# A change to a kernel

A Trainium2 kernel in raw Bass. Each change is traced through the code before it is run; then its result is given, and at the end why.

## The inputs

From the reference program:

~~~python
D_MODEL = 1024
BATCH = 1
SEQ = 256
DEPTH = 2
GRID_W = 64
CTX_LEN = 256
EPS = 1e-6
ROPE_THETA = 10000.0
Q_BLOCK = 128
FOURIER_WIDTH = D_MODEL // 4
FOURIER_GROUPS = 4
FOURIER_GROUP_DIM = FOURIER_WIDTH // FOURIER_GROUPS
DIFF_WIDTH = D_MODEL - FOURIER_WIDTH
DIFF_HEAD_DIM = 64
DIFF_V_DIM = 2 * DIFF_HEAD_DIM
DIFF_HEADS = DIFF_WIDTH // DIFF_V_DIM
IN_WIDTH_EVEN = 3 * DIFF_WIDTH + FOURIER_WIDTH
ATTN_SCALE = DIFF_HEAD_DIM ** -0.5
LAMBDA_STD = 0.1
CONV_WIDTH = 31
D_FF = -(-8 * D_MODEL // (3 * 256)) * 256
HEAD_DIM = 64
CONV_CH = 256
CONV_WIDTH_2 = 3
HGRN_HEADS = 4
HGRN_DK = 64
HGRN_DV = 64
HGRN_QK = HGRN_HEADS * HGRN_DK
HGRN_WIDTH = HGRN_HEADS * HGRN_DV
CHUNK = 64
FOX_HEADS = 8
FOX_WIDTH = FOX_HEADS * HEAD_DIM
MIX_WIDTH = CONV_CH + HGRN_WIDTH + FOX_WIDTH
MIX_IN_SIZES = (CONV_CH, CONV_CH, CONV_CH,
                HGRN_QK, HGRN_QK, HGRN_WIDTH, HGRN_WIDTH,
                FOX_WIDTH, FOX_WIDTH, FOX_WIDTH, FOX_HEADS)
D_FF_2 = 2816
def setup_inputs(seed=0):
    out = dict(first_inputs(seed))
    for name, value in second_inputs(seed + 1).items():
        if name != "x":
            out[name + "_2"] = value
    return out
def setup_inputs(seed=0):
    import zlib
    import numpy as np
    out = dict(_drawn_inputs(seed))
    spreads = {}
    factors = {'ev_lambda_q2': 8.0,
     'od_pw1_b': 6.774,
     'od_dw_b': 3.988,
     'od_ln_b': 5.133,
     'od_pw2_b': 3.319,
     'ffn1_norm_2': 3.728,
     'hgrn_out_gain_2': 7.802,
     'fox_q_gain_2': 8.0,
     'fox_k_gain_2': 8.0,
     'ffn2_norm_2': 5.632}
    for name, (base, spread) in spreads.items():
        noise = np.random.default_rng([zlib.crc32(name.encode()), seed]).standard_normal(out[name].shape)
        drawn = base * np.exp(spread * noise) if base else spread * noise
        out[name] = __import__('jax').numpy.asarray(drawn.astype(out[name].dtype))
    for name, factor in factors.items():
        out[name] = (out[name] * factor).astype(out[name].dtype)
    return out
~~~

## The kernel

This version passes the check below. Parts that the changes do not touch are left out, as marked.

~~~python
from contextlib import ExitStack
import numpy as np
import concourse.bass as bass
from concourse import mybir
F32 = mybir.dt.float32
F32R = mybir.dt.float32r
U8 = mybir.dt.uint8
ALU = mybir.AluOpType
ACT = mybir.ActivationFunctionType
AX = mybir.AxisListType
P = 128
D = 1024
KD = D // P
T = 2
# ... lines 15 to 17 left out
NC = KF // 2
HALF = 256
CH = 2 * HALF
SLAB = 2048
RING = 4
# ... lines 23 to 25 left out
GRID_W, ROPE_THETA, HD = 64, 10000.0, 64
# ... lines 27 to 31 left out
PERIOD = 160
FREQ = PERIOD // 2 + 1
# ... lines 34 to 73 left out
    def up(self, name, key=0, step=1):
        assert (name, key) not in self.table, (name, key)
        shared = SEMAPHORE.get(name, name)
        self.n[shared] = self.n.get(shared, 0) + step
        self.table[name, key] = self.n[shared]
        return self.sem(name), step
    def at(self, name, key=0):
        return self.sem(name), 1 if self.known is None else self.known[name, key]
# ... lines 82 to 84 left out
    slabs, first, dense = [], {}, []
# ... lines 86 to 94 left out
    def add(parts, split=True):
# ... lines 96 to 113 left out
        first[name] = len(dense)
# ... lines 115 to 130 left out
        first[name] = len(dense)
# ... lines 132 to 138 left out
    for half in range(2):
# ... lines 140 to 144 left out
        for half in range(2):
# ... lines 146 to 149 left out
        for half in range(2):
            in_slab(c, half)
    ada(0, 4, 0)
    for half in range(2):
# ... lines 154 to 198 left out
DOWNS = [(4, 0), (NC, 1), (4, 0), (NC, 1), (NC, None), (4, None), (NC, None), (NC, None), (4, None), (NC, None)]
# ... lines 200 to 213 left out
def program(nc, A, out, known):
    ctx = ExitStack()
    with ctx:
        counts = Counts(nc, ctx, known)
        up, at = counts.up, counts.at
# ... lines 219 to 227 left out
        hi = [place(f"hi{r}", [P, SLAB], F32R) for r in range(RING)]
        lo = [place(f"lo{r}", [P, SLAB], F32R) for r in range(RING)]
        X = place("X", [P, T, D])
        scr_at = used_bytes[0]
        XTh = place("XTh", [P, KD, S], F32R)
        XTl = place("XTl", [P, KD, S], F32R)
# ... lines 234 to 243 left out
        COLS = place("COLS", [P, A["cols"].shape[1]])
# ... lines 245 to 261 left out
        bank = [ctx.enter_context(nc.psum_tensor(f"bank{b}", [P, 512], F32)) for b in range(8)]
        acc = [[bank[4 + 2 * t + n] for n in range(2)] for t in range(T)]
        tok = [slice(t * P, (t + 1) * P) for t in range(T)]
# ... lines 265 to 287 left out
        UR = tile_at("UR", [P, T, D], ht_at + 8192)
# ... lines 289 to 295 left out
        FWD = tile_at("FWD", [P, T, T, 2, FREQ], cst_at)
# ... lines 297 to 338 left out
        slabs, first, dense = weight_slabs(A)
# ... lines 340 to 352 left out
        def tensor_engine(pe):
            def ready(d):
                pe.wait_ge(*at("hi", d))
                pe.wait_ge(*at("lo", d))
                return d % RING
            def three(dst, xh, xl, wh, wl, start, stop):
                pe.matmul(dst, xh, wh, start=start, stop=False)
                pe.matmul(dst, xh, wl, start=False, stop=False)
                return pe.matmul(dst, xl, wh, start=False, stop=stop)
            def half_chunk(d, half, groups, signal=True, between=None):
                r = ready(d)
                for k in range(4):
                    if between is not None and k == 2:
                        between()
                    kk = 4 * half + k
# ... lines 368 to 370 left out
                if signal:
                    last.then_inc(*up("used", d))
# ... lines 373 to 391 left out
            def half_gate(l, mod, h, b):
                pe.wait_ge(*at("ones"))
                pe.wait_ge(*at("ada_part", (l, mod, h, KD - 1)))
                pe.matmul(b[:, :], ONES[:, :], ROW[:, h * 512:(h + 1) * 512], start=True,
                          stop=True).then_inc(*up("gate_sum", (l, mod, h)))
            def half_turn(l, mod, h, b):
# ... lines 398 to 405 left out
                pe.wait_ge(*at("ada_part", (l, mod, h, KD - 1)))
# ... lines 407 to 417 left out
            def turn_half(mod, h):
                pe.wait_ge(*at("row", (0, mod, h)))
                for k in range(4):
                    kk = 4 * h + k
# ... lines 422 to 424 left out
            pe.wait_ge(*at("cs"))
# ... lines 426 to 450 left out
            def diff_scores(u):
# ... lines 452 to 454 left out
                for c in range(2):
                    cs = slice(c * HD, (c + 1) * HD)
# ... lines 457 to 584 left out
            def fourier_rows(t):
                r = ready(first["down0"])
                for n in range(2):
                    kk = 2 * DOWN0[0] + n
                    sh, sl = XTh[:, kk, tok[t]], XTl[:, kk, tok[t]]
                    w = [(hi[r][:, n * D + m * 512:n * D + m * 512 + 512], lo[r][:, n * D + m * 512:n * D + m * 512 + 512])
# ... lines 591 to 621 left out
            fourier_rows(1).then_inc(*up("used", first["down0"]))
            def normed_first(p):
                return p in SHIFTED or p == 3
            def turn(p, t):
# ... lines 626 to 628 left out
                elif p == 3:
# ... lines 630 to 638 left out
            def down(p, xh, xl, late, order=None, before=None, after=None):
                nslab, d = DOWNS[p][0], first[f"down{p}"]
                order = order or range(nslab)
                def products(s, t):
                    r = (d + s) % RING
                    for n in range(2):
                        kk = 2 * order[s] + n
                        sh, sl = xh[:, kk, tok[t]], xl[:, kk, tok[t]]
                        w = [(hi[r][:, n * D + m * 512:n * D + m * 512 + 512], lo[r][:, n * D + m * 512:n * D + m * 512 + 512])
# ... lines 648 to 655 left out
                for s in range(1 if p == 0 else 0, nslab - 3):
                    ready(d + s)
# ... lines 658 to 660 left out
                    products(s, 1).then_inc(*up("used", d + s))
# ... lines 662 to 665 left out
                for s in range(nslab - 3, nslab):
                    ready(d + s)
# ... lines 668 to 673 left out
                products(nslab - 3, 1).then_inc(*up("used", d + nslab - 3))
                if p < 9 and not normed_first(p):
                    turn(p, 0)
                products(nslab - 2, 1).then_inc(*up("used", d + nslab - 2))
                if normed_first(p):
                    turn(p, 0)
                products(nslab - 1, 1).then_inc(*up("used", d + nslab - 1))
            def first_chunk(p):
                d = first[f"up{p}"]
                def products(half, t):
                    r = (d + half) % RING
                    for k in range(4):
                        kk = 4 * half + k
                        last = three(bank[t][:, :], XTh[:, kk, tok[t]], XTl[:, kk, tok[t]],
                                     hi[r][:, k * CH:(k + 1) * CH], lo[r][:, k * CH:(k + 1) * CH], kk == 0, kk == KD - 1)
                    return last
                ready(d)
# ... lines 691 to 694 left out
                ready(d + 1)
# ... lines 696 to 698 left out
                products(0, 1).then_inc(*up("used", d))
                products(1, 1).then_inc(*up("used", d + 1))
            def first_chunks(p, between, after):
                d = first[f"up{p}"]
                def products(c, half, t):
                    r = (d + 2 * c + half) % RING
                    for k in range(4):
                        kk = 4 * half + k
                        last = three(bank[2 * c + t][:, :], XTh[:, kk, tok[t]], XTl[:, kk, tok[t]],
                                     hi[r][:, k * CH:(k + 1) * CH], lo[r][:, k * CH:(k + 1) * CH], kk == 0, kk == KD - 1)
# ... lines 709 to 711 left out
                for c in range(2):
                    for half in range(2):
                        ready(d + 2 * c + half)
                        products(c, half, 0)
                        if (c, half) == (1, 0):
# ... lines 717 to 720 left out
                for c in range(2):
                    products(c, 0, 1).then_inc(*up("used", d + 2 * c))
                    if c:
                        between()
                    products(c, 1, 1).then_inc(*up("used", d + 2 * c + 1))
            def x_groups(c):
                return [(bank[2 * (c % 2) + t], XTh, XTl, t) for t in range(T)]
# ... lines 728 to 764 left out
                        half_turn(l, mod, h, bank[1])
                if p in SHIFTED:
                    pe.wait_ge(*at("gate_full", (*FFN_GATE[p], 1)))
                if p == 0:
                    pe.wait_ge(*at("mods", (1, 1, 0, "full")))
                down(p + 1, HTh, HTl, late, after=ada_in_down if p == 0 else None)
            def before_w_out(s):
                pe.wait_ge(*at("o_hi", DOWN0[s]))
                pe.wait_ge(*at("o_lo", DOWN0[s]))
            def last_pair():
                pe.wait_ge(*at("diff_out", N - 1))
# ... lines 776 to 789 stand in the diff
                pe.wait_ge(*at("conv_in", 3))
                if c:
                    pe.wait_ge(*at("conv_row", (c - 1, 1)))
                pe.matmul(bank[6][:, :], INV[0:FREQ + 1, 0, :], ZR[0:FREQ + 1, c, :, :].rearrange("p o n -> p (o n)"),
                          start=True, stop=False)
                pe.wait_ge(*at("conv_zi", c))
                pe.matmul(bank[6][:, :], INV[0:FREQ, 1, :], ZI[c % 2][0:FREQ, :, :].rearrange("p o n -> p (o n)"),
                          start=False, stop=True).then_inc(*up("conv_rows", c))
            d = first["up1"]
            def taps():
                pe.wait_ge(*at("tap_in", 4))
                for cs in range(2):
                    for q in range(4):
                        rows = slice(32 * q, 32 * q + TAPS)
                        last = pe.matmul(bank[4 + q][0:FREQ, cs * HALF:(cs + 1) * HALF], TAPD[rows, cs, :], TAPW[rows, :],
                                         start=True, stop=True, tile_position=(32 * q, 0))
                last.then_inc(*up("tap_freq"))
            first_chunks(1, taps, lambda: None)
            for c in range(1, 4):
                if c == 1:
                    pe.wait_ge(*at("tap_row", 3))
# ... lines 811 to 822 stand in the diff
                for k in (2 * i, 2 * i + 1):
                    for t in range(T):
                        pe.wait_ge(*at("ln_normed", t))
                        last = pe.transpose(bank[i][:, (k % 2) * S + t * P:(k % 2) * S + (t + 1) * P],
                                            CV[:, t, k * P:(k + 1) * P], IDENT[:, :])
                last.then_inc(*up("ln_turned", i))
            def before_pw2(s):
                pe.wait_ge(*at("ln_hi", s))
                pe.wait_ge(*at("ln_lo", s))
            def gate_here():
                pe.wait_ge(*at("ln_silu", 1))
                for h in range(2):
                    half_gate(1, 2, h, bank[h])
            pe.wait_ge(*at("conv_row", (3, 1)))
            pe.wait_ge(*at("mods", (1, 4, 1, "full")))
            down(2, XTh, XTl, gate_here, before=before_pw2)
# ... lines 839 to 855 left out
            def hgrn_products(l, i, lhs, rhs, b):
                for h in range(HG_H):
                    for t in range(T):
                        part = slice((h % 2) * HD, (h % 2 + 1) * HD)
                        o = (2 * t + h // 2) * P
                        last = pe.matmul(bank[b + h % 2][:, o:o + P], lhs[part, h // 2, tok[t]],
                                         rhs[part, h // 2, tok[t]], start=True, stop=True)
                last.then_inc(*up("hg_prod", (l, i)))
            def hgrn_cross(l, b):
                for h in range(HG_H):
                    part = slice((h % 2) * HD, (h % 2 + 1) * HD)
                    o = h // 2 * P
                    last = pe.matmul(bank[b + h % 2][:, o:o + P], K1[part, h // 2, tok[0]], Q1[part, h // 2, tok[1]],
# ... lines 869 to 901 left out
            def fox_scores(l, i):
                b0 = 2 if i % 2 else 4
                places = [(t, (t + 1) * P, 0 if t else 2 * P) for t in (1, 0)]
                for t, n, o in places:
                    for x in range(2):
                        part = slice(64 * x, 64 * x + HD)
                        pe.matmul(bank[b0 + x][:, o:o + n], QKT[part, i, tok[t]], QKT[part, 4 + i, 0:n], start=(t == 1), stop=False)
# ... lines 909 to 911 left out
                for t, n, o in places:
                    for x in range(2):
                        rows, one = slice(64 * x, 64 * x + 64), 2 * i + x
# ... lines 915 to 924 left out
            def fox_values(l, i):
                for x in range(2):
# ... lines 927 to 930 left out
                    v = [UM[:, kt, c:c + HD] for kt in range(T)]
# ... lines 932 to 941 left out
            def mix(p):
# ... lines 943 to 945 left out
                for t in range(T):
                    for k in range(KD):
                        last = pe.matmul(bank[7][:, t * FOX_H:(t + 1) * FOX_H], FULL[:, k, tok[t]], WF[:, k, :],
                                         start=(k == 0), stop=(k == KD - 1))
                last.then_inc(*up("fox_z", l))
                for s in range(2, 12):
# ... lines 952 to 960 left out
                    elif s == 4:
# ... lines 962 to 965 left out
                    elif s == 6:
                        pe.wait_ge(*at("fox_c", l))
                        hgrn_level(l, 1)
                    elif s >= 7:
# ... lines 970 to 975 left out
                    elif s == 10:
# ... lines 977 to 990 left out
                r = ready(d + 12)
                def gate_columns(t):
                    for k in range(KD):
                        wh, wl = hi[r][:, k * HALF:(k + 1) * HALF], lo[r][:, k * HALF:(k + 1) * HALF]
                        last = three(bank[t][:, 0:HALF], XTh[:, k, tok[t]], XTl[:, k, tok[t]], wh, wl, k == 0, k == KD - 1)
# ... lines 996 to 1003 left out
                gate_columns(1).then_inc(*up("used", d + 12))
                e, sums = first[f"down{p + 1}"], sums_of(p + 1)
                def result(s, t, parts=(0, 1)):
                    q = ready(e + s)
                    pe.wait_ge(*at("y_hi", (l, s)))
                    pe.wait_ge(*at("y_lo", (l, s)))
                    for n in parts:
                        kk = 2 * s + n
                        sh, sl = XTh[:, kk, tok[t]], XTl[:, kk, tok[t]]
                        w = [(hi[q][:, n * D + m * 512:n * D + m * 512 + 512], lo[q][:, n * D + m * 512:n * D + m * 512 + 512])
# ... lines 1014 to 1044 left out
                result(0, 1).then_inc(*up("used", e))
# ... lines 1046 to 1052 left out
                result(1, 1, (1,)).then_inc(*up("used", e + 1))
                result(2, 1).then_inc(*up("used", e + 2))
                turn(p + 1, 0)
                result(3, 1).then_inc(*up("used", e + 3))
# ... lines 1057 to 1060 left out
        def scalar_engine(act):
            def split(d):
                if d >= len(dense):
                    return
                g, r = dense[d], d % RING
                act.wait_ge(*at(f"landed{g % RAW}", (g, 1)))
                if d >= RING:
                    act.wait_ge(*at("used", d - RING))
                act.activation(hi[r][:, :], raw[g % RAW][:, :], ACT.Copy).then_inc(*up("hi", d))
            def ada_row(h, b):
                act.wait_ge(*at("ada_turned", (0, 3, h)))
                act.wait_ge(*at("ada_used", (0, 4, 2 * h + 1)))
                act.activation(ROW[0:98, h * CH:(h + 1) * CH], b[0:98, :], ACT.Copy).then_inc(*up("row", (0, 4, h)))
            def bias_rows(l, mod):
                act.dma_start(GATE[:, int(mod == 5), :],
                              A["ada_b"][l, mod * D:(mod + 1) * D].partition_broadcast(P)).then_inc(*up(f"bias{mod}", l, 16))
# ... lines 1077 to 1079 left out
            act.dma_start(COLS[:, :], A["cols"]).then_inc(*up("cols_in", 0, 16))
# ... lines 1081 to 1085 left out
            act.activation(CS[:, :, 0:2], col("c", 2 * KD).rearrange("p (c k) -> p k c", c=2), ACT.Silu).then_inc(*up("cs"))
            junk = FULL[:, 0:4, :].rearrange("p k s -> p (k s)")
            def squares(n, src, loaded):
                act.wait_ge(*at(loaded))
                for t in range(T):
# ... lines 1091 to 1093 left out
                    act.activation(ST[:, o:o + 1], ST[:, o:o + 1], ACT.Sqrt, scale=1.0 / D,
                                   bias=col("eps", 1)).then_inc(*up("std_in", (n, t)))
# ... lines 1096 to 1118 left out
            def from_x(c):
                a, b2 = COLS5[c]
                b = bank[2] if c == 1 else bank[0]
                act.wait_ge(*(at("used", d + 2 * c + 1) if c < 2 else at("x_pass", c)))
                if c == 1:
                    act.activation(UROW[:, 0, a:a + HALF], b[:, 0:HALF], ACT.Copy)
                    last = act.activation(UROW[:, 0, b2:b2 + HALF], b[:, HALF:CH], ACT.Copy)
                else:
                    last = act.activation(UROW[:, 0, a:a + CH], b[:, :], ACT.Copy)
                last.then_inc(*up("uc_act", (c, "x")))
            def from_ctx(c):
                o = COLS5[c][0] - DW
                act.wait_ge(*at("used", d + 2 * c + 1))
                act.activation(CROW[:, 0, o:o + CH], bank[2][:, :], ACT.Copy).then_inc(*up("uc_act", (c, "c")))
# ... lines 1133 to 1174 left out
            def diff_softmax(u):
# ... lines 1176 to 1180 left out
                for c, pb in ((0, P0[j]), (1, P1[j])):
                    act.activation(pb[:, :], bank[scored[j][c]][:, :], ACT.Exp, bias=st[:, c:c + 1],
# ... lines 1183 to 1197 left out
            def pair_norm(i, n):
                ss = SS[:, :, 2 * i:2 * i + 2 * n]
                act.wait_ge(*at("diff_sq", 4 * (i + n) - 1))
                act.activation(ss, ss, ACT.Sqrt, scale=1.0 / VD, bias=col("eps", 1)).then_inc(*up("diff_std", i))
            def four(step):
# ... lines 1203 to 1206 left out
                elif step == 2:
                    act.wait_ge(*at("four_c"))
                    act.activation(ZT[:, :, :], b[:, :].rearrange("p (m s) -> p m s", m=2), ACT.Copy).then_inc(*up("four_z"))
            def o_high(i):
                k = 2 * (i % 2)
                high("o_hi", i, XTh[:, 2 * i:2 * i + 2, :], OT[:, k:k + 2, :], at("o_full", i))
# ... lines 1213 to 1242 left out
            def rows(p, t):
# ... lines 1244 to 1249 left out
                act.activation(st, st, ACT.Sqrt, scale=1.0 / D, bias=col("eps", 1)).then_inc(*up("std", (p, t)))
            def turn(p, t):
                for h in range(2):
                    ks = slice(4 * h, 4 * h + 4)
                    high("xt_hi", (p, t, h), XTh[:, ks, tok[t]], FULL[:, ks, tok[t]], at("full", (p, t, h)))
            def down(p, late, after=None):
# ... lines 1256 to 1258 left out
                for s in range(nslab - 3):
                    if late is not None and s == 0:
                        late()
                    split(d + s + RING)
# ... lines 1263 to 1267 left out
                split(d + nslab - 3 + RING)
                split(d + nslab - 2 + RING)
                if two_first(p):
                    split(d + nslab - 1 + RING)
                rows(p, 1)
            def first_chunk(p):
                d = first[f"up{p}"]
                turn(p, 1)
                if not two_first(p):
                    split(d - 1 + RING)
                if p not in SHIFTED:
# ... lines 1279 to 1282 left out
                    act.activation(ST[:, 0:T], ST[:, 0:T], ACT.Sqrt, scale=1.0 / D, bias=col("eps", 1)).then_inc(*up("std2", p))
                if p in FFNS:
                    table(ACT.Silu, (p, "silu"))
                split(d + RING)
            def ffn(p):
# ... lines 1288 to 1292 left out
                for c in range(NC):
                    if c == 0:
# ... lines 1295 to 1301 left out
                        elif p == 2:
                            act.wait_ge(*at("added", (1, 1)))
                            bias_rows(1, 5)
                    else:
                        split(d + 2 * c + RING)
                        turn_chunk(c - 1, bank[4])
                    act.wait_ge(*at("used", d + 2 * c + 1))
# ... lines 1309 to 1311 left out
                    split(d + 2 * c + 1 + RING)
# ... lines 1313 to 1319 left out
            ffn(0)
            def conv_row(c, t):
                act.wait_ge(*at("conv_rows", c))
                act.activation(CV[:, t, c * HALF:(c + 1) * HALF], bank[6][:, t * HALF:(t + 1) * HALF], ACT.Copy,
                               accum_out=LN[:, t, c:c + 1]).then_inc(*up("conv_row", (c, t)))
            d = first["up1"]
            for c in range(4):
                if c == 0:
                    first_chunk(1)
                    act.wait_ge(*at("tap_freq"))
                    for q in range(4):
# ... lines 1331 to 1337 stand in the diff
                            conv_row(c - 2, t)
# ... lines 1339 to 1344 stand in the diff
                conv_row(2, t)
            for t in range(T):
                conv_row(3, t)
            junk2 = FULL[:, 0:4, :].rearrange("p k s -> p (k s)")
            for t in range(T):
                act.wait_ge(*at("ln_mean", t))
                if t:
                    act.wait_ge(*at("ln_sq", 0))
                act.activation(junk2, CV[:, t, :], ACT.Square, bias=LN[:, t, 5:6],
                               accum_out=LN[:, t, 6:7]).then_inc(*up("ln_sq", t))
                act.wait_ge(*at("ln_sq", t))
                act.activation(LN[:, t, 7:8], LN[:, t, 6:7], ACT.Sqrt, scale=1.0 / D,
                               bias=col("eps", 1)).then_inc(*up("ln_std", t))
            table(ACT.Silu, "ln_silu")
            for i in range(4):
                act.wait_ge(*at("ln_turned", i))
                for k in (2 * i, 2 * i + 1):
                    last = act.activation(FULL[:, k, :], bank[i][:, (k % 2) * S:(k % 2 + 1) * S], ACT.Silu,
                                          scale=col("od_ln_g")[:, k:k + 1], bias=col("od_ln_b")[:, k:k + 1])
                last.then_inc(*up("ln_silu", i))
                high("ln_hi", i, XTh[:, 2 * i:2 * i + 2, :], FULL[:, 2 * i:2 * i + 2, :], at("ln_silu", i))
# ... lines 1366 to 1381 left out
            def fox_softmax(l, i):
                b0 = 2 if i % 2 else 4
                act.wait_ge(*at("fox_low", (l, i)))
                for x in range(2):
                    if i >= 2:
                        act.wait_ge(*at("fox_pturned", (l, i - 2, x)))
                    for t in (1, 0):
                        n, o = (t + 1) * P, 0 if t else 2 * P
                        last = act.activation(FP[i % 2][x][:, o:o + n], bank[b0 + x][:, o:o + n], ACT.Exp,
                                              bias=fox_stat(i, 3 * x + (0 if t else 2), 1), accum_out=fox_stat(i, 6 + 2 * x + t, 1))
# ... lines 1392 to 1407 left out
            def mix(p):
                l, d = MIXES[p], first[f"up{p}"]
                def rows_of(c):
                    act.wait_ge(*at("used", d + 2 * c + 1))
# ... lines 1412 to 1475 left out
                act.wait_ge(*at("used", d + 12))
# ... lines 1477 to 1480 left out
                high("y_hi", (l, 0), XTh[:, 0:2, :], CBT[:, :, :], at("c3_out", l))
# ... lines 1482 to 1495 left out
                high("y_hi", (l, 1), XTh[:, 2:4, :], bank[4][:, :].rearrange("p (k s) -> p k s", k=2), at("y_turned", (l, 1)))
# ... lines 1497 to 1501 left out
                high("y_hi", (l, 2), XTh[:, 4:6, :], bank[2][:, :].rearrange("p (k s) -> p k s", k=2), at("y_turned", (l, 2)))
                split(d + 16)
                fox_values(l, 3)
                high("y_hi", (l, 3), XTh[:, 6:8, :], bank[3][:, :].rearrange("p (k s) -> p k s", k=2), at("y_turned", (l, 3)))
# ... lines 1506 to 1513 left out
        def vector_engine(dve):
            def split(d):
                if d >= len(dense):
                    return
                g, r = dense[d], d % RING
                dve.wait_ge(*at(f"landed{g % RAW}", (g, 1)))
                if d >= RING:
                    dve.wait_ge(*at("used", d - RING))
                dve.wait_ge(*at("hi", d))
                dve.tensor_tensor(lo[r][:, :], raw[g % RAW][:, :], hi[r][:, :].bitcast(F32), ALU.subtract).then_inc(*up("lo", d))
            def ada_mods(l, mod, b):
                n = (0, 1, None, 2, 3)[mod]
                sums = b[:, 0:2 * KD].rearrange("p (k c) -> p k c", c=2)
                o = vec[f"ada_b{l}"] + mod * KD
                bias = COLS[:, o:o + KD]
                dve.wait_ge(*at("ada_turned", (l, mod)))
                dve.tensor_tensor(MODS[:, l, n, :], sums[:, :, 0], bias, ALU.add).then_inc(*up("mods", (l, n, 0)))
# ... lines 1531 to 1535 left out
            def ada_quarter(l, mod, s):
                g, h = first["ada", l, mod, s], s // 2
                w = raw[g % RAW][:, :].rearrange("p (k n) -> p k n", k=4)
                part = ROW[:, h * CH:(h + 1) * CH]
                dve.wait_ge(*at(f"landed{g % RAW}", (g, 1)))
                if s % 2 == 0:
# ... lines 1542 to 1544 left out
                    elif mod == 5 and l == 0:
# ... lines 1546 to 1549 left out
                for k in range(4):
                    kk = 4 * (s % 2) + k
                    if kk == 0:
                        m = dve.tensor_scalar(part, w[:, k, :], CS[:, kk, 0:1], None, ALU.mult)
                    else:
                        dve.wait_ge(*at("ada_part", (l, mod, h, kk - 1)))
                        m = dve.scalar_tensor_tensor(out=part, in0=w[:, k, :], scalar=CS[:, kk, 0:1], in1=part, op0=ALU.mult,
                                                     op1=ALU.add)
                    m.then_inc(*up("ada_part", (l, mod, h, kk)))
            def half_mods(l, mod, h, b):
# ... lines 1560 to 1562 left out
                bias = COLS[:, o + 4 * h:o + 4 * h + 4]
                dve.wait_ge(*at("ada_turned", (l, mod, h)))
                if n % 2 == 0:
                    dve.tensor_tensor(MODS[:, l, n, ks], sums[:, ks, 0], bias, ALU.add).then_inc(*up("mods", (l, mod, h, "full")))
                    return
                gain = col(f"mix{l}" if n == 1 else f"ffn{l}")
                dve.tensor_tensor(MODS[:, l, n, ks], sums[:, ks, 0], bias, ALU.add).then_inc(*up("mods", (l, mod, h, "sum")))
# ... lines 1570 to 1572 left out
            def half_gate(l, mod, h, b):
                part = GATE[:, int(mod == 5), h * 512:(h + 1) * 512]
                dve.wait_ge(*at(f"bias{mod}", l))
                dve.wait_ge(*at("gate_sum", (l, mod, h)))
                dve.tensor_tensor(part, b[:, :], part, ALU.add).then_inc(*up("gate_full", (l, mod, h)))
            def first_mods(mod, h):
# ... lines 1579 to 1581 left out
                bias = COLS[:, o + 4 * h:o + 4 * h + 4]
                dve.wait_ge(*at("ada_turned", (0, mod, h)))
                dve.tensor_tensor(MODC[:, mod, ks], sums[:, ks, 1], bias, ALU.add).then_inc(*up("modc", (mod, name)))
                dve.tensor_tensor(MODS[:, 0, mod, ks], sums[:, ks, 0], bias, ALU.add).then_inc(*up("mods", (0, mod, name, 0)))
# ... lines 1586 to 1633 left out
            def from_x(c):
                a, b2 = COLS5[c]
                b = bank[3] if c == 1 else bank[1]
                dve.wait_ge(*(at("used", d + 2 * c + 1) if c < 2 else at("x_pass", c)))
# ... lines 1638 to 1643 left out
            def from_ctx(c):
                o = COLS5[c][0] - DW
                dve.wait_ge(*at("used", d + 2 * c + 1))
                dve.tensor_copy(CROW[:, 1, o:o + CH], bank[3][:, :]).then_inc(*up("uc_dve", (c, "c")))
# ... lines 1648 to 1758 left out
            def o_low(i):
                k = 2 * (i % 2)
                ks = slice(2 * i, 2 * i + 2)
                low("o_lo", i, XTl[:, ks, :], OT[:, k:k + 2, :], XTh[:, ks, :], at("o_hi", i))
# ... lines 1763 to 1793 left out
            def residual(p, t):
# ... lines 1795 to 1799 left out
                else:
                    dve.wait_ge(*at("used", first[f"down{p}"] + DOWNS[p][0] - 1))
                for n in range(2):
                    cols = slice(n * 512, n * 512 + 512)
                    src = sums_of(p)[t][n][:, :]
                    if gate is None:
                        half = 0.5 if DOWNS[p][0] == NC else 1.0
                        last = dve.scalar_tensor_tensor(out=X[:, t, cols], in0=src, scalar=half, in1=X[:, t, cols],
                                                        op0=ALU.mult, op1=ALU.add)
                    else:
                        if p == 2:
                            dve.tensor_tensor(XN[:, t, cols], src, B2[:, cols], ALU.add).then_inc(*up("down_bias", (t, n)))
                            dve.wait_ge(*at("down_bias", (t, n)))
                            src = XN[:, t, cols]
                        last = dve.tensor_tensor(XN[:, t, cols], src, GATE[:, gate, cols], ALU.mult)
# ... lines 1815 to 1819 left out
            def rows(p, t):
                residual(p, t)
                if t == 1 and two_first(p):
                    split(first[f"up{p}"] - 1 + RING)
# ... lines 1824 to 1834 left out
            def turn(p, t):
                for h in range(2):
                    b = turn_bank(p, t, h)
                    ks = slice(4 * h, 4 * h + 4)
                    dve.wait_ge(*at("turned", (p, t, h)))
                    if p in SHIFTED:
                        l, n = SHIFTED[p]
                        for k in range(4):
                            kk = 4 * h + k
                            last = dve.tensor_scalar(FULL[:, kk, tok[t]], b[:, k * P:(k + 1) * P], MODS[:, l, n + 1, kk:kk + 1],
                                                     MODS[:, l, n, kk:kk + 1], ALU.mult, ALU.add)
                    else:
                        last = dve.tensor_tensor(FULL[:, ks, tok[t]], b[:, :].rearrange("p (k s) -> p k s", k=4),
                                                 col(GAINS[p])[:, ks].unsqueeze(2).broadcast_to([P, 4, P]), ALU.mult)
                    last.then_inc(*up("full", (p, t, h)))
                for h in range(2):
                    ks = slice(4 * h, 4 * h + 4)
                    low("xt_lo", (p, t, h), XTl[:, ks, tok[t]], FULL[:, ks, tok[t]], XTh[:, ks, tok[t]],
                        at("xt_hi", (p, t, h)))
            def down(p, late, after=None):
                nslab, d = DOWNS[p][0], first[f"down{p}"]
                for s in range(nslab - 3):
                    if late is not None and s == 0:
                        late()
                    split(d + s + RING)
# ... lines 1860 to 1864 left out
                if p - 1 in MIXES:
                    rows(p, 1)
                    split(d + nslab - 3 + RING)
                else:
                    split(d + nslab - 3 + RING)
                    split(d + nslab - 2 + RING)
                    rows(p, 1)
            def first_chunk(p):
                d = first[f"up{p}"]
                turn(p, 1)
                if p - 1 in MIXES:
                    split(d - 2 + RING)
                if not two_first(p):
                    split(d - 1 + RING)
# ... lines 1879 to 1881 left out
                split(d + RING)
            def ffn(p, during=None):
# ... lines 1884 to 1893 left out
                for c in range(NC):
# ... lines 1895 to 1898 left out
                    else:
                        split(d + 2 * c + RING)
# ... lines 1901 to 1903 left out
                    for t in range(T):
                        b = bank[2 * (c % 2) + t]
                        dve.wait_ge(*at("gated_ffn", (f, c, t)))
                        if p in SHIFTED:
                            last = dve.tensor_tensor(HID[:, t, :], SG[:, t, :], b[:, HALF:CH], ALU.mult)
                        else:
                            last = dve.scalar_tensor_tensor(out=HID[:, t, :], in0=b[:, HALF:CH], scalar=ST[:, t:t + 1],
                                                            in1=SG[:, t, :], op0=ALU.mult, op1=ALU.mult)
                        last.then_inc(*up("hidden", (f, c, t)))
                    split(d + 2 * c + 1 + RING)
# ... lines 1914 to 1928 left out
            def multiply(c):
                cos, sin = (bank[4 + n][0:FREQ, :].rearrange("p (o n) -> p o n", o=T) for n in range(2))
                wc, ws = (WH[0:FREQ, n, c * HALF:(c + 1) * HALF].unsqueeze(1).broadcast_to([FREQ, T, HALF]) for n in range(2))
                zr, zi, p0, p1 = ZR[0:FREQ, c, :, :], ZI[c % 2][0:FREQ, :, :], ZP[0][0:FREQ, :, :], ZP[1][0:FREQ, :, :]
                dve.wait_ge(*at("tap_row", 3))
                dve.wait_ge(*at("conv_freq", c))
                if c >= 1:
                    dve.wait_ge(*at("conv_zi", c - 1))
                if c >= 2:
                    dve.wait_ge(*at("conv_rows", c - 2))
                dve.tensor_tensor(zr, cos, wc, ALU.mult)
                dve.tensor_tensor(p0, sin, ws, ALU.mult).then_inc(*up("conv_part", (c, 0)))
                dve.wait_ge(*at("conv_part", (c, 0)))
                dve.tensor_tensor(zr, zr, p0, ALU.add).then_inc(*up("conv_zr", c))
                dve.tensor_tensor(zi, sin, wc, ALU.mult)
                dve.tensor_tensor(p1, cos, ws, ALU.mult).then_inc(*up("conv_part", (c, 1)))
                dve.wait_ge(*at("conv_part", (c, 1)))
                dve.tensor_tensor(zi, zi, p1, ALU.subtract).then_inc(*up("conv_zi", c))
            d = first["up1"]
            for c in range(4):
# ... lines 1949 to 1969 stand in the diff
                    ada_quarter(*unit)
            multiply(3)
            split(d + 7 + RING)
            for t in range(T):
                dve.wait_ge(*at("conv_row", (3, t)))
                dve.tensor_reduce(LN[:, t, 4:5], LN[:, t, 0:4], AX.X, ALU.add).then_inc(*up("ln_sum", t))
                dve.wait_ge(*at("ln_sum", t))
                dve.tensor_scalar(LN[:, t, 5:6], LN[:, t, 4:5], -1.0 / D, None, ALU.mult).then_inc(*up("ln_mean", t))
            for t in range(T):
                dve.wait_ge(*at("ln_std", t))
# ... lines 1980 to 1984 left out
            for i in range(4):
                low("ln_lo", i, XTl[:, 2 * i:2 * i + 2, :], FULL[:, 2 * i:2 * i + 2, :], XTh[:, 2 * i:2 * i + 2, :],
# ... lines 1987 to 2095 left out
            def hgrn_heads(l, step):
# ... lines 2097 to 2105 left out
                elif step == 1:
# ... lines 2107 to 2116 left out
            def mix(p):
                l, d = MIXES[p], first[f"up{p}"]
                qk = UM[:, :, o_fq:o_fv]
                def rows_of(c):
                    dve.wait_ge(*at("used", d + 2 * c + 1))
# ... lines 2122 to 2174 left out
                for o in (32, 96):
                    rows = slice(o, o + 32)
# ... lines 2177 to 2266 left out
        def gpsimd_engine(pool):
            pool.memset(CS[:, :, :], 0.0).then_inc(*up("cs_zero"))
            pool.memset(ONES[:, :], 1.0).then_inc(*up("ones"))
            pool.wait_ge(*at("used", first["w_in"] + 9))
# ... lines 2271 to 2280 left out
            pool.dma_start(FWD[:, :, :, :, :], A["forward"]).then_inc(*up("conv_const", 0, 16))
            pool.dma_start(INV[:, :, :], A["inverse"]).then_inc(*up("conv_const", 1, 16))
# ... lines 2283 to 2287 left out
            pool.dma_start(ZR[FREQ:FREQ + 1, :, :, :], A["conv_bias"]).then_inc(*up("conv_in", 3, 16))
# ... lines 2289 to 2322 left out
        def sync_engine(sp):
            for g, (_, parts) in enumerate(slabs):
                r = g % RAW
                if g >= RAW:
# ... lines 2327 to 2333 left out
                    else:
                        sp.wait_ge(*at("hi", freed))
                        sp.wait_ge(*at("lo", freed))
                for n, (dst, src) in enumerate(parts(raw[r])):
                    sp.dma_start(dst, src).then_inc(*up(f"landed{r}", (g, n), 16))
            for t in range(T):
                sp.wait_ge(*at("added", (9, t)))
                sp.dma_start(out[0, tok[t], :], X[:, t, :]).then_inc(*up("stored", t, 16))
# ... lines 2342 to 2348 left out
def constants():
# ... lines 2350 to 2363 left out
    for kt in range(T):
# ... lines 2365 to 2393 left out
    row = np.repeat(np.arange(rows, dtype=np.float32), GRID_W)
    colm = np.tile(np.arange(GRID_W, dtype=np.float32), rows)
    half = HD // 2
# ... lines 2397 to 2407 left out
def columns(inputs):
# ... lines 2409 to 2430 left out
    bias = np.asarray(inputs["od_dw_b"])[0].reshape(1, 4, 1, HALF)
# ... lines 2432 to 2451 left out
~~~

## The check

Each version is built for the chip and then run in the instruction-level simulator with its race detector on. The run must end, and the outputs must be finite and agree with the reference within bounds. A version can fail by a data race, a semaphore race, a deadlock, NaN or inf, wrong values, a read of memory that it has not written, or a refusal by the build. The simulator fills memory that was never written with NaN and refuses most reads of bytes that still belong to an earlier tile.

## Change 1, to the kernel above

~~~diff
--- before.py
+++ after.py
@@ -776,14 +776,28 @@
                 turn_pair(2, bank[3])
             down(0, XTh, XTl, last_pair, DOWN0, before_w_out)
             ffn(0)
-            def forward(c):
+            def forward(c, kts=(0, 1)):
                 pe.wait_ge(*at("conv_const", 1))
-                for o in range(T):
-                    for kt in range(T):
-                        pe.wait_ge(*at("gated", (c, kt)))
-                        for cs in range(2):
-                            last = pe.matmul(bank[4 + cs][0:FREQ, o * HALF:(o + 1) * HALF], FWD[:, kt, o, cs, :],
-                                             UR[:, kt, c * HALF:(c + 1) * HALF], start=(kt == 0), stop=(kt == T - 1))
+                cols = slice(c * HALF, (c + 1) * HALF)
+                def tile(t):
+                    for cs in range(2):
+                        pe.matmul(bank[4 + cs][0:FREQ, t * HALF:(t + 1) * HALF], FWD[:, t, t, cs, :], UR[:, t, cols],
+                                  start=(t == 0), stop=False)
+                def edges(first):
+                    for kt, cs in ((1, first), (0, 1 - first)):
+                        o, r = 1 - kt, 96 * (1 - kt)
+                        last = pe.matmul(bank[4 + cs][0:FREQ, o * HALF:(o + 1) * HALF], FWD[r:r + 32, kt, o, cs, :],
+                                         UR[r:r + 32, kt, cols], start=False, stop=(first == 1), tile_position=(r, 0))
+                    return last
+                if 0 in kts:
+                    pe.wait_ge(*at("gated", (c, 0)))
+                    tile(0)
+                if 1 not in kts:
+                    return
+                pe.wait_ge(*at("gated", (c, 1)))
+                edges(0)
+                tile(1)
+                last = edges(1)
                 last.then_inc(*up("conv_freq", c))
             def inverse(c):
                 pe.wait_ge(*at("conv_zr", c))
@@ -811,12 +825,29 @@
                     forward(0)
                     continue
                 pe.wait_ge(*at("biased", (c - 2, 1, 1)))
+                if c == 3:
+                    break
                 half_chunk(d + 2 * c, 0, x_groups(c))
                 inverse(c - 2)
                 forward(c - 1)
                 half_chunk(d + 2 * c + 1, 1, x_groups(c))
+            for t in range(T):
+                for half in range(2):
+                    r = ready(d + 6 + half)
+                    for k in range(4):
+                        kk = 4 * half + k
+                        last = three(bank[2 + t][:, :], XTh[:, kk, tok[t]], XTl[:, kk, tok[t]], hi[r][:, k * CH:(k + 1) * CH],
+                                     lo[r][:, k * CH:(k + 1) * CH], kk == 0, kk == KD - 1)
+                    if t == 1:
+                        last.then_inc(*up("used", d + 6 + half))
+                if t == 0:
+                    last.then_inc(*up("conv_first"))
+                    inverse(1)
+                    forward(2)
+            pe.wait_ge(*at("conv_zi", 2))
+            forward(3, (0,))
+            forward(3, (1,))
             inverse(2)
-            forward(3)
             inverse(3)
             pe.wait_ge(*at("biased", (3, 1, 1)))
             for i in range(4):
@@ -1331,7 +1362,7 @@
                         act.activation(WH[0:FREQ, :, q * HALF:(q + 1) * HALF],
                                        bank[4 + q][0:FREQ, :].rearrange("p (c n) -> p c n", c=2),
                                        ACT.Copy).then_inc(*up("tap_row", q))
-                else:
+                elif c < 3:
                     split(d + 2 * c + RING)
                     if c >= 2:
                         for t in range(T):
@@ -1339,6 +1370,11 @@
                 for t in range(T):
                     act.wait_ge(*at("biased", (c, t, 0)))
                     act.activation(SG[:, t, :], SG[:, t, :], ACT.Sigmoid).then_inc(*up("sigmoid", (c, t)))
+                    if (c, t) == (3, 0):
+                        for n in range(T):
+                            conv_row(1, n)
+                if c == 3:
+                    split(d + 2 * c + RING)
                 split(d + 2 * c + 1 + RING)
             table(ACT.Sqrt, "ln_sqrt")
             for t in range(T):
@@ -1949,21 +1985,35 @@
                 if c == 0:
                     first_chunk(1)
                     dve.wait_ge(*at("conv_in", 3))
-                else:
+                elif c < 3:
                     multiply(c - 1)
                     split(d + 2 * c - 1 + RING)
-                dve.wait_ge(*at("used", d + 2 * c + 1))
-                if c:
-                    dve.wait_ge(*at("gated", (c - 1, 1)))
                 cs, gs = slice(c * HALF, (c + 1) * HALF), slice(D + c * HALF, D + (c + 1) * HALF)
-                for t in range(T):
+                def bias(t):
                     b = bank[2 * (c % 2) + t]
                     dve.tensor_tensor(SG[:, t, :], b[:, HALF:CH], B1[:, gs], ALU.add).then_inc(*up("biased", (c, t, 0)))
                     dve.tensor_tensor(HID[:, t, :], b[:, 0:HALF], B1[:, cs], ALU.add).then_inc(*up("biased", (c, t, 1)))
-                for t in range(T):
+                def gated(t):
                     dve.wait_ge(*at("sigmoid", (c, t)))
                     dve.wait_ge(*at("biased", (c, t, 1)))
                     dve.tensor_tensor(UR[:, t, cs], HID[:, t, :], SG[:, t, :], ALU.mult).then_inc(*up("gated", (c, t)))
+                if c:
+                    dve.wait_ge(*at("gated", (c - 1, 1)))
+                if c < 3:
+                    dve.wait_ge(*at("used", d + 2 * c + 1))
+                    for t in range(T):
+                        bias(t)
+                    for t in range(T):
+                        gated(t)
+                else:
+                    dve.wait_ge(*at("conv_first"))
+                    bias(0)
+                    gated(0)
+                    multiply(2)
+                    dve.wait_ge(*at("used", d + 7))
+                    bias(1)
+                    gated(1)
+                    split(d + 5 + RING)
                 if c:
                     split(d + 2 * c + RING)
                 for unit in CONV_ADA[c]:
~~~

### Trace

1. Hunks in order.
 - PE `forward(c, kts)`: the full 2x2 products into banks 4 and 5 become two full-K tiles (kt = o) plus two K=32 "edges" per pair, at row tiles 0 and 96. Waits on `gated` are split by token tile.
 - PE loop: c=3 breaks out. Chunk 3 runs token tile by token tile on banks 2 and 3, with new semaphore `conv_first`. `inverse(1)` and `forward(2)` stand between the tiles; then come a wait on `conv_zi` 2, `forward(3)` in two calls, `inverse(2)`, `inverse(3)`.
 - ACT, two hunks: at c=3, `conv_row(1, n)` moves after the first sigmoid and `split(d+10)` after both.
 - DVE: the bias and gate steps become functions. At c=3 the order is bias(0), gated(0), `multiply(2)`, bias(1), gated(1), `split(d+9)`, `split(d+10)`.

2. Does the edge arithmetic cover everything dropped? The dropped part is kt≠o outside 32 rows. `PERIOD = 160`, a tile has 128 tokens, `CONV_WIDTH = 31`. One circular transform of 160 holds a tile and at most 32 more positions, while the filter needs 30. The constants' lines are mostly left out, but an o=0 transform taking rows of kt=1 beyond 31 would have more than 160 positions and alias. The tokens next to tile 0 are rows 0..31 of kt=1, and those before tile 1 are rows 96..127 of kt=0. `o, r = 1 - kt, 96 * (1 - kt)` gives (kt=1, o=0, r=0) and (kt=0, o=1, r=96). That is the right side in both cases.

3. Does every (bank, column half) get both contributions? By hand for one c:
 - tile(0): bank 4 and bank 5, columns 0:256, start=True.
 - edges(0): (kt=1, cs=0) into bank 4 columns 0:256; (kt=0, cs=1) into bank 5 columns 256:512.
 - tile(1): banks 4 and 5, columns 256:512, start=False.
 - edges(1): (kt=1, cs=1) into bank 5 columns 0:256; (kt=0, cs=0) into bank 4 columns 256:512.
 Each of the four regions gets exactly one tile and one edge.

4. Is one start per bank enough? The Trainium skill's PSUM page says `first_mm` clears the bits of the whole 2 KiB bank over the written quadrants, and a later write overwrites where the bit is clear and adds where it is set. M=81 covers quadrants 0 to 2 in every product. Bank 5's right half is first met by edges(0), bit clear, so it overwrites; tile(1) then adds. Bank 4's right half is first met by tile(1), then edges(1) adds. No second start clears a partial sum. Stop comes once per bank, in edges(1).

5. Do different row tiles meet in one bank? The PSUM page warns that two row tiles writing one bank at once collide. edges(0) issues r=0 on bank 4 and r=96 on bank 5; edges(1) issues r=0 on bank 5 and r=96 on bank 4. Two neighbouring edges therefore never share a bank, and between the two pairs stands tile(1), which uses all 128 rows and overlaps either row tile. The swap `1 - first` closes this one. Operands: FWD and UR slices both start at partition r with 32 rows, matching `tile_position=(r, 0)`; output starts at partition 0.

6. Is the increment on `last` enough for four regions? The tensor engine page states that matmuls complete in issue order, also across row tiles. `last` is the final edge, so `conv_freq` covers all.

7. Can `forward` overwrite banks 4 and 5 while `multiply` still reads? forward(2) follows inverse(1), which waits `conv_zi` 1, the end of multiply(1). forward(3) no longer has inverse(2) before it, but `pe.wait_ge(*at("conv_zi", 2))` was put there. multiply(2)'s bank reads feed `conv_part` (2,0) and (2,1), waited before `conv_zi` 2 is raised. Ordered.

8. Chunk 3 on PE: d+6 in one slot, d+7 in the next. t=0 writes bank 2 with kk 0..7, start at kk=0, stop at kk=7; t=1 does the same on bank 3. Chunk 1 used those banks, and `biased` (1,1,1) is waited before the break. `used` d+6 then d+7 are raised only at t=1, after the last reading of each slab and in ascending order. DVE's bias(0) reads bank 2 after `conv_first`, while PE goes on to banks 6, 4, 5 and 3.

9. Deadlock, traced at c=3. PE needs hi/lo of d+6 and d+7: ACT splits them at c=1, DVE at c=1 and c=2. `conv_first` goes up. DVE: bias(0), then waits `sigmoid` (3,0). ACT reaches it after split(d+9), which needs `used` d+5, raised by PE in c=2. ACT then waits `conv_rows` 1: inverse(1) needs multiply(1) and `conv_row` (0,1), both from c=2. forward(2) needs `gated` (2,1), also c=2. DVE multiply(2) gets `conv_freq` 2. PE t=1 raises `used` d+7; DVE bias(1); ACT sigmoid (3,1); DVE gated(1); forward(3,(1,)) proceeds. No ring of waits.

10. Would the old place of ACT's split(d+10) have blocked? It waits `used` d+6, now raised at t=1 behind forward(2); it stands after the sigmoids, so nothing DVE awaits at c=3 before split(d+10) lies behind it. DVE's splits still run d+9, d+10, d+11, so raw slabs are freed in the earlier order. RAW's value is left out; the order does not change.

11. Bank 6 and `ZI`: inverse(2) waits `conv_row` (1,1), which ACT raises at c=3 once. ACT calls conv_row(0) at c=2, (1) at c=3, then (2) and (3): no key repeats, none missing. multiply(2) writes `ZI[0]` after `conv_rows` 0; multiply(3) writes `ZI[1]` after `conv_rows` 1, and inverse(1) is issued well before.

12. SG and HID reuse: the wait on `gated` (2,1) precedes bias(0), and gated instructions complete in order on DVE. `UR[:, 1, 768:1024]` written by gated(1) is disjoint from what forward(3,(0,)) reads (kt=0). The edge reading kt=0 comes later and only reads.

13. New semaphore `conv_first`: `up` and `at` both use key 0. Creation and sharing in `Counts` are left out; the default `SEMAPHORE.get(name, name)` gives it its own name. The parameter `first` shadows the dictionary only inside `edges`.

14. Weighing: no fault is met. The riskiest new access is the K=32 edge at r=96 adding into a bank opened by another product; it is closed by the single `start=(t == 0)` and the alternating banks. What remains is the left-out constants and the semaphore count. The forecast is that the version will pass.

Verdict before the run: it passes the check (chance of passing: 88 in 100).

### Result

The version failed with a data race.

~~~text
PsumBankConflict: PSUM bank conflict (core 0): PE WRITE(bank5) and the earlier PE WRITE(bank5) both use PSUM bank 5, partitions 0-31, and nothing orders them: the earlier instruction is PE instruction #1782 and engine PE is only synchronized with PE instructions through #1766. PSUM collision: two Tensor Engine matmuls from different row tiles (stationary operands at SBUF partitions 96 and 0, tiling mode 32x128) write the same PSUM bank quadrant (partitions 0-80 and 0-80) without ordering. The PE array runs different row tiles of one tiling mode concurrently; on trn2 this is NRT error 1004 (PSUM_COLLISION) at 4 or more fp32 columns per matmul and silently wrong sums at 1-2 columns.
Prior Instruction I-2310 :  PE Matmult out=[dt.float32@bank5_set+256:[[512, 81], [1, 256]]] in=[dt.float32@UR_116_set+196608:[[2048, 32], [1, 256]], dt.float32@FWD_126_set+62451:[[648, 32], [1, 81]]] start_tensor_calc=False stop_tensor_calc=False tile_size=(32, 128) tile_position=(96, 0) 
Current Instruction I-2313 :  PE Matmult out=[dt.float32@bank5_set:[[512, 81], [1, 256]]] in=[dt.float32@UR_116_set+1024:[[2048, 32], [1, 256]], dt.float32@FWD_126_set+405:[[648, 32], [1, 81]]] start_tensor_calc=False stop_tensor_calc=True tile_size=(32, 128) tile_position=(0, 0) 
~~~

## Trying a fix

The message names PE #1782 (I-2310) as the earlier write: stationary rows from partition 96, bank 5, columns 256:512. The current I-2313 has stationary rows from partition 0, bank 5, columns 0:256. In `forward`, these are the second product of `edges(0)` and the first of `edges(1)`. Step 5 cleared the pair because `tile(1)` stands between, but PE is synchronized only through #1766: for the check, queue position does not order different row tiles of one tiling mode on one bank and quadrant. The line `last = edges(1)` sets it off, issued with no wait. Bank 4 repeats the slip, partition 0 first and 96 second. One completion wait before `edges(1)` must cover both. Reusing `conv_freq` needs no new semaphore and keeps narrow edges; banks by token tile would rewrite `multiply`. Successive `forward` calls are separated by `conv_zi`.

~~~diff
--- before.py
+++ after.py
@@ -796,6 +796,7 @@
                     return
                 pe.wait_ge(*at("gated", (c, 1)))
-                edges(0)
+                edges(0).then_inc(*up("conv_freq", (c, "edge")))
                 tile(1)
+                pe.wait_ge(*at("conv_freq", (c, "edge")))
                 last = edges(1)
                 last.then_inc(*up("conv_freq", c))
~~~

The increment sits on the later edge of the first pair, and matmuls complete in issue order, so its wait covers both banks before the second pair. The final increment follows that wait, and the next edge increment follows `conv_zi`, hence DVE's counted wait. `conv_freq` now rises twice per chunk, with distinct keys. PE waits only for work already issued, so no deadlock arises. Left-out semaphore sharing and a fault hidden later remain the risks; passing is likely. Chance of passing: 84 in 100.

The patched version passed the check.

The run confirms that one self-wait on `conv_freq` before `edges(1)` orders both pairs for the check; the patched version was not run on a chip. It cures the fault: the narrow edges and the token-tile order of chunk 3 stay. Given up is any overlap of `edges(1)` with the end of `edges(0)`, while `tile(1)` still stands before the wait. Semaphore sharing in left-out lines was named as a risk, and the pass met no fault there. The try's sentence on successive `forward` calls holds from chunk to chunk only: between `forward(3, (0,))` and `forward(3, (1,))` stands a wait on `gated`, not on `conv_zi`, and the first of them issues no edge.

## Why change 1 failed

The Trainium skill's PSUM page decides the case: software must order different row tiles that write one bank, and disjoint columns of one bank and quadrant still collide. Before the change, `forward` had no row tiles, and `taps` gives each row tile its own `bank[4 + q]`.

The run does not show whether a chip would be harmed: the collision needs both row tiles writing the bank at the same time, and the two full-row matmuls of `tile(1)` stand between them in the queue.

The trace in hindsight. Step 5 asked the right question and closed it too early. That a full-row matmul orders two row tiles was assumed, while the page quoted in that step leaves the synchronization to software. Listing each edge as (bank, row tile) gives (4, 0), (5, 96), then (5, 0), (4, 96): each bank meets both row tiles, which was visible before the run.

Step 5's remark that neighbouring edges never share a bank is true inside a pair but does not cover the two pairs together. Step 14 repeated the error by calling the access "closed by the single `start=(t == 0)` and the alternating banks".

Step 6's completion order supports one increment on `last`, and in the patched version one on the later edge of `edges(0)`. It does not show that matmuls do not overlap.

To carry over. When a change adds matmuls with several `tile_position` rows, list every PSUM bank with the row tiles that write it, and require that a semaphore wait or an explicit drain orders the writes of two different row tiles of one tiling mode on one bank and quadrant, even when other matmuls stand between them.
